# A change to a kernel

A Trainium2 kernel in raw Bass. Each change is traced through the code before it is run; then its result is given, and at the end why.

## The inputs

From the reference program:

~~~python
D_MODEL = 1024
BATCH = 1
SEQ = 256
DEPTH = 2
GRID_W = 64
CTX_LEN = 256
D_MIX = D_MODEL
HEAD_DIM = 64
ATT_W = D_MIX // 2
N_HEADS = ATT_W // HEAD_DIM
N_KV_HEADS = 2
GQA_GROUP = N_HEADS // N_KV_HEADS
KV_W = N_KV_HEADS * HEAD_DIM
CONV_W = D_MIX // 4
FOUR_W = D_MIX - ATT_W - CONV_W
FOUR_HEADS = 4
FOUR_HEAD_DIM = FOUR_W // FOUR_HEADS
CONV_K = 31
WINDOW = 128
BLOCK = 128
ROPE_BASE = 10000.0
EPS = 1e-6
NEG_INF = -1e30
SPLITS = (ATT_W, KV_W, KV_W, ATT_W, CONV_W, CONV_W, CONV_W, FOUR_W, FOUR_W)
IN_W = ATT_W + 2 * KV_W + ATT_W + 3 * CONV_W + 2 * FOUR_W
DEPTH_2 = 1
ROPE_THETA = 10000.0
RMS_EPS = 1e-6
Q_BLOCK = 128
A_HEADS = 8
A_KV_HEADS = 2
IDX_HEADS = 4
IDX_DIM = 64
TOPK_MAX = 256
B_PATTERNS = ((128, 1), (512, 4), (2048, 16))
B_N_GROUPS = 3
B_HEADS = 8
MEM_LEN = 256
M_HEADS = 4
M_HEAD_DIM = 128
BRANCH_WIDTH = 512
N_BRANCHES = 3
MOE_GROUPS = 4
EXPERTS_PER_GROUP = 4
N_EXPERTS = 16
MOE_TOPK = 2
EXPERT_HIDDEN = 512
IN_WIDTH = 6212
def setup_inputs(seed=0):
    out = dict(first_inputs(seed))
    for name, value in second_inputs(seed + 1).items():
        if name != "x":
            out[name + "_2"] = value
    return out
def setup_inputs(seed=0):
    import zlib
    import numpy as np
    out = dict(_drawn_inputs(seed))
    spreads = {}
    factors = {'attn_sink': 8.0,
     'conv_b': 3.333,
     'conv_ln_g': 4.75,
     'conv_ln_b': 3.989,
     'b_four': 4.503,
     'g_mem_2': 8.0,
     'b_gate_2': 2.725,
     'b_group_2': 29.84,
     'b_sub_2': 43.792,
     'g_final_2': 7.774,
     'g_ffn_2': 6.942}
    for name, (base, spread) in spreads.items():
        noise = np.random.default_rng([zlib.crc32(name.encode()), seed]).standard_normal(out[name].shape)
        drawn = base * np.exp(spread * noise) if base else spread * noise
        out[name] = jnp.asarray(drawn.astype(out[name].dtype))
    for name, factor in factors.items():
        out[name] = (out[name] * factor).astype(out[name].dtype)
    return out
~~~

## The kernel

This version passes the check below. Parts that the changes do not touch are left out, as marked.

~~~python
from contextlib import ExitStack
import numpy as np
import concourse.bass as bass
from concourse import mybir
ALU = mybir.AluOpType
ACT = mybir.ActivationFunctionType
AX = mybir.AxisListType
F32 = mybir.dt.float32
P = 128
D = 1024
KT = D // P
SEQ = 256
TT = SEQ // P
# ... lines 14 to 18 left out
N_EXP, EPG, TOPK = 16, 4, 64
NEG = -1e30
GONE = -3e38
EPS = 1e-6
CB, CA, KK, VV, QQ, FU, GA, GC, GF = 0, 2, 4, 5, 6, 10, 12, 16, 18
# ... lines 24 to 40 left out
ADA_BLOCKS = 4
# ... lines 42 to 54 left out
    bank = 1 if what == "ada" or x == GATES - 1 else 0
    before = [fill_of(0, *f)[0] for f in FILLS[0][:n - ADA_BLOCKS] if (f[0] == "ada") == bank]
# ... lines 57 to 65 left out
PAIRS = N_EXP // 2
N_UNITS = BASE + PAIRS * PAIR_UNITS
PLACES, RING_AT = 22, 13
AGAIN = PAIR_UNITS * (PAIRS - 2) + PLACES
CAP = 64
PASSES = SEQ // CAP
EC = PASSES * N_EXP + 2
COL = {}
_n = 0
for _name, _w in [("c", 16), ("b_ada0", 24), ("b_ada1", 24), ("norm_g0", 8), ("norm_g1", 8), ("final_g", 8),
                  ("g_mix", 8), ("g_mem", 8), ("g_ffn", 8), ("b_gate", 24),
                  ("conv_w0", 62), ("conv_w1", 62), ("conv_b0", 2), ("conv_b1", 2), ("ln_g0", 2), ("ln_g1", 2),
                  ("ln_b0", 2), ("ln_b1", 2), ("b_four0", 2), ("b_four1", 2), ("sink", 16), ("b_route", 40),
                  ("eps", 1), ("eps_eps", 1)]:
    COL[_name] = (_n, _n + _w)
    _n += _w
N_COL = _n
# ... lines 83 to 89 stand in the diff
N_C0 = _n
C1 = {}
_n = 0
for _name, _w in [("cos", 256), ("sin", 256), ("dft0", 256), ("dft1", 256), ("bc", 128), ("bs", 128),
                  ("band0", 512), ("band1", 512)]:
    C1[_name] = (_n, _n + _w)
    _n += _w
N_C1 = _n
# ... lines 98 to 104 left out
def constants():
    f = np.float32
    c0, c1, c2 = np.zeros((P, N_C0), f), np.zeros((P, N_C1), f), np.zeros((P, N_C2), f)
    i = np.arange(P)
    c0[:, slice(*C0["ident"])] = np.eye(P)
    c0[:, slice(*C0["ones_d"])] = 1.0 / D
    c0[:, slice(*C0["ones_c"])] = 1.0 / CONV_W
    c0[:, slice(*C0["tri"])] = np.concatenate([(i[:, None] < i[None, :]), np.ones((P, P))], 1)
# ... lines 113 to 119 stand in the diff
        d = i % 32
        freq = f(10000.0) ** (-np.arange(half, dtype=f) / f(half))
        ang = (pos_of[d // half][:, tok].astype(f) * freq[d % half][:, None]).astype(f)
        c[:, slice(*table["cos"])] = np.cos(ang)
        c[:, slice(*table["sin"])] = np.sin(ang) * np.where(i % HD < 32, -1, 1)[:, None]
    rope(c1, C1, 16, np.stack([tok // 64, tok % 64]))
    rope(c2, C2, 32, tok[None])
# ... lines 127 to 147 left out
def build(nc, w_stream, ada_in, x_in, mem_in, cols_in, wfour_in, wsmall_in, c0_in, c1_in, c2_in, gf_in, mv_kept, mem_kept, rows, out):
    ctx = ExitStack()
    with ctx:
        def sb(name, shape):
            return ctx.enter_context(nc.sbuf_tensor(name, shape, F32))
        def sem(name):
            return ctx.enter_context(nc.semaphore(name))
        ring = sb("ring", [P, SLOTS, UNIT, KT * P])
        X = sb("X", [P, 2, KT, SEQ])
        H = sb("H", [P, 2, KT, SEQ])
        PR = sb("PR", [P, 2 * IN1, SEQ])
        UN = sb("UN", [P, 4352])
        Y = sb("Y", [P, 16, SEQ])
        NB = sb("NB", [P, 2048])
        RS, RI, SA = (NB[:, n:n + 512] for n in (0, 512, 1024))
        RT = NB[:, 1536:2048].rearrange("p (b n) -> p b n", b=2)
        MOD = sb("MOD", [P, DEPTH, ADA, 2])
        MODF = MOD.rearrange("p l t s -> p (l t) s")
# ... lines 166 to 173 left out
        SQ = sb("SQ", [P, 2, 512])
        c0 = sb("c0", [P, N_C0])
# ... lines 176 to 182 left out
        wsmall = sb("wsmall", [P, KT, 24])
        NP = ctx.enter_context(nc.sbuf_tensor("NP", [P, 3], mybir.dt.int32))
        IW = sb("IW", [P, TT, 8])
        M8 = sb("M8", [P, TT, 8])
        RO = sb("RO", [P, 192])
        warm = sb("warm", [P, 24])
        CM = sb("CM", [P, TT, N_EXP])
        RV = sb("RV", [P, 2, TT])
# ... lines 191 to 197 left out
        CV = UN[:, 1144:2168].rearrange("p (t s n) -> p t s n", t=2, s=2)
        FT = UN[:, 2168:3192].rearrange("p (t n) -> p t n", t=4)
        VT = UN[:, 3192:3704].rearrange("p (t n) -> p t n", t=4)
# ... lines 201 to 210 left out
        MA = X1[:, 512:1024].rearrange("p (t n) -> p t n", t=TT)
        RL = X1[:, 1024:2048].rearrange("p (h n) -> p h n", h=4)
# ... lines 213 to 219 left out
        SEL = E1[:, 5632:5888].rearrange("p (t n) -> p t n", t=TT)
        PX = E1[:, 5888:5888 + TT * EC].rearrange("p (t n) -> p t n", t=TT)
        MK1 = E1[:, 6032:6064].rearrange("p (t n) -> p t n", t=TT)
        CN = E1[:, 6064:6072]
        SW = X1[:, 0:256].rearrange("p (t n) -> p t n", t=TT)
        SWT = X1[:, 256:512]
        XT = H[:, 0, :, :].rearrange("p k n -> p (k n)").rearrange("p (t n) -> p t n", t=TT)
# ... lines 227 to 239 stand in the diff
        Y1, X0, H1 = (x.rearrange("p k n -> p (k n)") for x in (Y, X[:, 0, :, :], H[:, 1, :, :]))
        ASIDE = {
            0: MORE[:, 0:2048], 1: UN[:, 0:2048], 2: UN[:, 2048:4096], 3: SP[:, 0:2048], 4: SP[:, 2048:4096], 5: SP[:, 4096:6144],
            6: E1[:, 6144:8192], 7: E1[:, 8192:10240], 8: CW[:, 0:2048], 9: CW[:, 2048:4096], 10: X1[:, 0:2048],
            11: Y1[:, 0:2048], 12: Y1[:, 2048:4096], 19: H1[:, 0:2048], 20: NB[:, 0:2048], 21: X0[:, 0:2048]}
        aside_in = {n: sem(f"aside_in{n}") for n in ASIDE}
        ADA0 = [x.rearrange("p (k n) -> p k n", n=512) for x in (
            Y1[:, 0:2048], Y1[:, 2048:4096], *(E1[:, a:a + 2048] for a in range(0, 10240, 2048)), MORE[:, 0:2048])]
        ada_landed = [sem(f"ada_landed{b}") for b in range(ADA_BLOCKS)]
        mem_first, mem_scaled, first_ms, first_root, m_inverse, mod_ready, open_ready, open_taken, mv_stored, mv_in = (
            sem(n) for n in ("mem_first", "mem_scaled", "first_ms", "first_root", "m_inverse", "mod_ready", "open_ready",
                             "open_taken", "mv_stored", "mv_in"))
        unit_in = [sem(f"unit_in{i}") for i in range(SLOTS)]
        unit_free = sem("unit_free")
        def place_of(n):
            place = n % PLACES
# ... lines 256 to 259 left out
        cols_in_s, c0_in_s, consts_in, c2_in_s, out_s = (
            sem(n) for n in ("cols_in", "c0_in", "consts_in", "c2_in", "out_stored"))
        gains_made, gains_root, mem_root, mem_normed, mem_stored, keys_in, keys_ready, keys_taken = (
            sem(n) for n in ("gains_made", "gains_root", "mem_root", "mem_normed", "mem_stored", "keys_in", "keys_ready",
                             "keys_taken"))
        x_in_s = [sem("x_in_lo"), sem("x_in_hi")]
        lin_ready, lin_taken = sem("lin_ready"), sem("lin_taken")
        aux_ready, aux_taken = sem("aux_ready"), sem("aux_taken")
        scores_ready, scores_taken = sem("scores_ready"), sem("scores_taken")
        bias_ready, probs_ready, sink_in = (sem(n) for n in ("bias_ready", "probs_ready", "sink_in"))
        fill_ready, fill_taken, gates_act, gated = (sem(n) for n in ("fill_ready", "fill_taken", "gates_act", "gated"))
        probs_scaled, gates_in = sem("probs_scaled"), sem("gates_in")
        silu_c, sinks_ready, pads_ready = sem("silu_c"), sem("sinks_ready"), sem("pads_ready")
        sq_ready, sq_added = sem("sq_ready"), sem("sq_added")
        dve_step = sem("dve_step")
        roped, conv_done, conv_sq, conv_norm, conv_act, four_even, four_odd = (
            sem(n) for n in ("roped", "conv_done", "conv_sq", "conv_norm", "conv_act", "four_even", "four_odd"))
        idx_mask, merged, gains_ready = sem("idx_mask"), sem("merged"), sem("gains_ready")
        NORMS = ["l0", "l1", "fin1", "mix"]
        ffn_in, ffn_scale, tk_ready, tk_in = (sem(n) for n in ("ffn_in", "ffn_scale", "tk_ready", "tk_in"))
        normed = {n: sem(f"normed_{n}") for n in NORMS}
        shifted = {n: sem(f"shifted_{n}") for n in ("l0", "l1")}
# ... lines 282 to 287 stand in the diff
        summed, squared, f_scale, f_rms, finished, f_inverse, gained, finished_lo = (
            sem(n) for n in ("summed", "squared", "f_scale", "f_rms", "finished", "f_inverse", "gained", "finished_lo"))
        (e_first, e_third, e_silu, e_hidden, e_turned, e_hid_in, e_gathered, e_te_in, e_y, e_y_lo, e_y_hi, e_sel, e_sw,
         e_swt, e_swt_in, e_out, pairs_in) = (sem(n) for n in (
             "e_first", "e_third", "e_silu", "e_hidden", "e_turned", "e_hid_in", "e_gathered", "e_te_in", "e_y", "e_y_lo",
             "e_y_hi", "e_sel", "e_sw", "e_swt", "e_swt_in", "e_out", "pairs_in"))
        def col(name, i=0, n=1):
            a = COL[name][0] + i
            return cols[:, a:a + n]
        def t0(name):
            return c0[:, slice(*C0[name])]
# ... lines 299 to 305 left out
        def item(q, ks, mask, vs, bank, scale, sink=None, to=None, qs=None):
# ... lines 307 to 345 left out
        first, scored_first, n, extra = {}, {}, 0, 0
# ... lines 347 to 355 left out
        turn = {}
# ... lines 357 to 360 left out
        def _(pe):
            mm, tr = nc.tensor.matmul, nc.tensor.transpose
            at = {"lin": 0, "aux": 0, "block": 0, "sq": 0, "owed": 0, "open": 0}
            def lin_bank(key=None):
                n = at["lin"]
                if n >= 2:
                    pe.wait_ge(lin_taken, n - 1)
                at["lin"] += 1
                if key is not None:
                    turn[key] = n
                return lin[n % 2]
            def aux_bank(key=None):
                n = at["aux"]
                if n >= 2:
                    pe.wait_ge(aux_taken, n - 1)
                at["aux"] += 1
                if key is not None:
                    turn[key] = n
                return aux[n % 2]
            def frees(m):
                if at["owed"]:
                    at["owed"] -= 1
                    m.then_inc(unit_free, 1)
# ... lines 384 to 397 left out
            def product(dst, rhs, wait_k=None, order=range(KT)):
                w = block_of_weights()
                for n, k in enumerate(order):
                    if wait_k:
                        wait_k(n)
                    m = mm(dst, w[:, k, :], rhs(k), start=n == 0, stop=n == KT - 1)
                    if n < KT - 1:
                        frees(m)
                return m
# ... lines 407 to 455 left out
            def projected_out(key, rhs, n, wait_k, order=range(KT)):
                for t in range(KT):
                    bank = aux_bank((*key, t))
                    product(bank[:, 0:n], rhs, wait_k if t == 0 else None, order).then_inc(aux_ready, 1)
# ... lines 460 to 609 left out
            for layer in range(DEPTH):
                L = f"l{layer}"
                ns = 2 if layer == 0 else 1
                for t in TILES1[4:] if layer == 0 else TILES1:
                    both = layer == 0 or t == KK
# ... lines 615 to 695 left out
            pe.wait_ge(lin_taken, turn["bv", 2, 1] + 1)
            pe.wait_ge(mv_in, 16)
            pe.wait_ge(aux_taken, turn["turn", ("in2", AV)] + 1)
            pe.wait_ge(idx_mask, 1)
            def gate(t, b):
                bank = lin_bank(("gate", t, b))
                product(bank[:, 0:SEQ], lambda k: H[:, 0, k, :]).then_inc(lin_ready, 1)
            def early_gate(i):
                if i in GATE_STEPS:
                    n = GATES_FROM + GATE_STEPS.index(i)
                    pe.wait_ge(fill_taken, n - 1)
                    product(sc[:, n % 2, 512:512 + SEQ], lambda k: H[:, 0, k, :]).then_inc(fill_ready, 1)
            attention("abm", early_gate)
            for mp in range(4):
                for n in range(max(EARLY, 6 * mp), 6 * mp + 6):
                    gate(*divmod(n, 3))
                if mp == 0:
                    turn["prefetch"] = at["block"] // UNIT + SLOTS
                    attended("abm")
                for b in range(3):
                    w = block_of_weights()
                    for i in range(2):
                        bank = aux_bank(("branch", 2 * mp + i, b))
                        for k in range(4):
                            m = mm(bank[:, 0:SEQ], w[:, 4 * i + k, :], Y[:, 4 * b + k, :], start=k == 0, stop=k == 3)
# ... lines 721 to 764 stand in the diff
                        for tt in range(TT):
                            a = 4 * half + k
                            m = mm(sc[:, 0, a * P:(a + 1) * P], TK[:, tt, a * P:(a + 1) * P], SEL[:, tt, :],
                                   start=tt == 0, stop=tt == TT - 1)
                    m.then_inc(e_gathered, 1)
            pe.wait_ge(tk_in, TT)
            pe.wait_ge(e_sel, 1)
            gather()
            pe.wait_ge(aux_taken, at["aux"])
            pe.wait_ge(lin_taken, at["lin"])
            assert at["owed"] == 0
            def experts(i, late=0, last=False):
                def unit(j):
                    n = PAIR_UNITS * (i if isinstance(i, int) else PAIRS - 1 if last else PAIRS - 2) + j
                    w, landed, rounds = place_of(n)
                    if not last:
                        pe.wait_ge(landed, 16 * (rounds + late))
                    elif n < AGAIN:
                        pe.wait_ge(landed, 16 * rounds)
                    else:
                        pe.wait_ge(landed, 16 * (rounds - 1) + 16 * late)
# ... lines 786 to 791 stand in the diff
                                c = slice(x * CAP, (x + 1) * CAP)
                                m = mm(bank[c, :], left[:, k, c], w[:, k % 2 * 2 + x, :], start=k == 0, stop=k == n_k - 1)
                                if x == 0 or k % 2 == 0:
                                    frees(m)
                                elif k < n_k - 1:
                                    m.then_inc(unit_free, 1)
                        if between and j == 0:
# ... lines 799 to 806 stand in the diff
                    pe.wait_ge(e_sw, 1)
                    for tt in range(TT):
                        m = tr(sc[:, 1, tt * P:(tt + 1) * P], SW[:, tt, :], t0("ident"))
                    m.then_inc(e_swt, 1)
                else:
                    pe.wait_ge(e_sel, i + 2)
                    gather([0])
# ... lines 814 to 817 left out
                for k in range(4):
                    m = tr(aux[0][:, k * P:(k + 1) * P], HS[:, k * P:(k + 1) * P], t0("ident"))
# ... lines 820 to 844 left out
        def _(sp):
# ... lines 846 to 862 left out
            with sp.Fori(1, full) as r:
                for slot in range(SLOTS):
                    sp.wait_ge(unit_free, SLOTS * r + slot - SLOTS + 1)
                    load(SLOTS * r + slot, slot)
            for u in range(SLOTS * full, turn["prefetch"]):
                sp.wait_ge(unit_free, u - SLOTS + 1)
                load(u, u % SLOTS)
            sp.wait_ge(aux_ready, V_TURN[first["abm"] + len(STAGES["abm"]) - 1] + 1)
            for n in range(RING_AT - 2):
                sp.dma_start(ASIDE[n], w_stream[BASE + n].rearrange("p b n -> p (b n)")).then_inc(aside_in[n], 16)
            again = turn["prefetch"] // SLOTS + 1
            for u in range(turn["prefetch"], min(head, SLOTS * again)):
                sp.wait_ge(unit_free, u - SLOTS + 1)
                load(u, u % SLOTS)
            with sp.Fori(again, head // SLOTS) as r:
                for slot in range(SLOTS):
                    sp.wait_ge(unit_free, SLOTS * r + slot - SLOTS + 1)
                    load(SLOTS * r + slot, slot)
            def load_expert(u, n):
                w, landed, _ = place_of(n)
                src = w_stream[u] if isinstance(u, int) else w_stream[bass.ds(u, 1)].rearrange("u p b n -> (u p) b n")
                sp.dma_start(w.rearrange("p (b n) -> p b n", b=UNIT), src).then_inc(landed, 16)
            for u in range(head // SLOTS * SLOTS, head):
                sp.wait_ge(unit_free, u - SLOTS + 1)
                load(u, u % SLOTS)
            sp.wait_ge(aux_ready, turn["branch", KT - 1, 2] + 1)
            for n in (RING_AT - 2, RING_AT - 1):
                load_expert(BASE + n, n)
            for n in range(RING_AT, RING_AT + SLOTS):
                sp.wait_ge(unit_free, BASE + n - RING_AT - SLOTS + 1)
# ... lines 893 to 899 stand in the diff
            for n in range(PLACES, AGAIN):
                sp.wait_ge(unit_free, BASE + n - PLACES + 1)
                load_expert(BASE + n, n)
            sp.wait_ge(pairs_in, 1)
            last_pair = sp.value_load(NP[0:1, 1:2], min_val=PAIRS - 1, max_val=PAIRS * PASSES - 1)
            with sp.If(last_pair > PAIRS - 1):
                with sp.Fori(PAIRS - 1, last_pair) as i:
                    for j in range(PAIR_UNITS):
                        sp.wait_ge(unit_free, BASE + PAIR_UNITS * (i - 1) + j + 1)
                        load_expert(BASE + PAIR_UNITS * (i % PAIRS) + j, PAIR_UNITS * (PAIRS - 2) + j)
            for n in range(AGAIN, PAIRS * PAIR_UNITS):
                sp.wait_ge(unit_free, BASE + PAIR_UNITS * (last_pair - 1) + n - AGAIN + 1)
                load_expert(BASE + n, n)
            for tt in range(TT):
                sp.wait_ge(finished, tt + 1)
                sp.wait_ge(finished_lo, tt + 1)
                sp.dma_start(out[tt], XT[:, tt, :]).then_inc(out_s, 16)
            sp.wait_ge(out_s, TT * 16)
        @block.scalar
        def _(act):
            fn = nc.scalar.activation
            at = {"lin": 0, "sq": 0, "warm": 0}
            def take():
                n = at["lin"]
                at["lin"] += 1
                act.wait_ge(lin_ready, n + 1)
                return lin[n % 2]
            ropes = [0]
            def half_turned(bank):
# ... lines 929 to 932 left out
                for q in range(4):
                    r = q ^ 1
                    to = RT[32 * q:32 * q + 32, n % 2, :]
                    if len(bank.shape) == 3:
                        ins = fn(to.rearrange("p (two i) -> p two i", two=TT), bank[32 * r:32 * r + 32, :, :], ACT.Copy)
                    else:
                        ins = fn(to, bank[32 * r:32 * r + 32, 0:SEQ], ACT.Copy)
# ... lines 940 to 1044 left out
            for layer in range(DEPTH):
# ... lines 1046 to 1056 left out
                for t in TILES1:
# ... lines 1058 to 1062 left out
                    if t == GF + 1:
                        act.wait_ge(mv_stored, 16)
                        act.wait_ge(mem_stored, 16)
                        for s in range(2):
                            for tt in range(TT):
                                x, bank = s * TT + tt, take()
                                ins = fn(VT[:, x, :], bank[:, 0:P], ACT.Copy)
                                if s < ns:
                                    ins = fn(FT[:, x, :], bank[:, P:384], ACT.Copy)
# ... lines 1072 to 1084 left out
                    ins = fn(P1[:, t, 0:n, :], bank, ACT.Sigmoid if t < CA else ACT.Copy)
                    if t in ROPED1:
                        ins = half_turned(bank)
# ... lines 1088 to 1129 left out
            for t in range(IN2):
                if t == AV:
                    fn(SQ[:, 0, 0:SEQ], take()[:, 0:SEQ], ACT.Copy).then_inc(lin_taken, 1)
                elif BV <= t < BV + 12:
                    if t % 4 < TT:
                        c = slice((t - BV) // 4 * 512, (t - BV) // 4 * 512 + 512)
                        fn(BVT[:, t % 4, c], take()[:, :], ACT.Copy).then_inc(lin_taken, 1)
                else:
# ... lines 1138 to 1140 left out
                    ins = fn(to, bank, ACT.Copy)
                    if t in ROPED2:
                        ins = half_turned(bank)
                    ins.then_inc(lin_taken, 1)
            def early_gate(i):
                if i in GATE_STEPS:
                    n = GATES_FROM + GATE_STEPS.index(i)
                    act.wait_ge(fill_ready, n + 1)
                    fn(GT(*divmod(n - GATES_FROM, 3)), sc[:, n % 2, 512:512 + SEQ], ACT.Copy).then_inc(fill_taken, 1)
            attention("abm", early_gate)
            act.wait_ge(fill_taken, GATES_FROM + EARLY)
            for t in range(KT):
                for b in range(3):
                    g = GT(t, b)
                    if 3 * t + b < EARLY:
                        fn(g, g, ACT.Sigmoid, bias=col("b_gate", b * KT + t)).then_inc(gates_in, 1)
                    else:
                        fn(g, take()[:, 0:SEQ], ACT.Sigmoid, bias=col("b_gate", b * KT + t)).then_inc(lin_taken, 1)
            warm_up(ACT.Sqrt)
            for k in range(KT):
                act.wait_ge(aux_taken, turn["out2", k] + 1)
                if k >= 2:
                    act.wait_ge(sq_added, (KT - 1) * at["sq"] + max(1, k - 2))
# ... lines 1164 to 1182 stand in the diff
                for half in halves:
                    act.wait_ge(e_gathered, 2 * n + half + 1)
                    fn(TE[:, 4 * half:4 * half + 4, :].rearrange("p k n -> p (k n)"), sc[:, 0, half * 512:(half + 1) * 512],
                       ACT.Copy).then_inc(e_te_in, 1)
            gathered(0)
            def experts(i, last=False):
                act.wait_ge(e_first, i + 1)
                fn(SG, lin[0][:, :], ACT.Silu).then_inc(e_silu, 1)
# ... lines 1191 to 1193 left out
                fn(HT.rearrange("p k n -> p (k n)"), aux[0][:, :], ACT.Copy).then_inc(e_hid_in, 1)
# ... lines 1195 to 1198 left out
                fn(YS[:, 0:512], aux[1][:, :], ACT.Copy).then_inc(e_y_lo, 1)
# ... lines 1200 to 1208 left out
            fn(YS[:, 512:1024], aux[0][:, :], ACT.Copy).then_inc(e_y_hi, 1)
# ... lines 1210 to 1245 left out
        def _(dve):
            v = nc.vector
            at = {"aux": 0, "step": 0, "sq": 0}
            def step(ins):
                at["step"] += 1
                ins.then_inc(dve_step, 1)
                return at["step"]
            def after(n):
                dve.wait_ge(dve_step, n)
            def take(key=None):
                n = at["aux"]
                assert key is None or turn[key] == n, (key, turn[key], n)
                at["aux"] += 1
                dve.wait_ge(aux_ready, n + 1)
                return aux[n % 2]
# ... lines 1261 to 1285 left out
            def modulation(chunk):
                bank = take(("mod", chunk)).rearrange("p (c j s) -> p c j s", c=4, j=ADA_BLOCKS)
                tiles = slice(16 * chunk, 16 * (chunk + 1))
                for s in range(2):
                    ins = v.tensor_tensor(MODF[:, tiles, s].rearrange("p (j c) -> p c j", c=4), bank[:, :, :, s],
# ... lines 1291 to 1356 left out
                        v.tensor_copy(it["to"], take()[:, 0:it["to"].shape[-1]]).then_inc(aux_taken, 1)
# ... lines 1358 to 1364 left out
            for layer in range(DEPTH):
# ... lines 1366 to 1408 left out
                def conv(n_taps):
                    for _ in range(min(n_taps, len(taps))):
# ... lines 1411 to 1413 left out
                        if k == 0:
                            ins = v.tensor_scalar(CV[:, t, 0:ns, :], u, w, col(f"conv_b{layer}", t), ALU.mult, ALU.add)
                        else:
                            ins = v.scalar_tensor_tensor(out=CV[:, t, 0:ns, :], in0=u, scalar=w, in1=CV[:, t, 0:ns, :],
# ... lines 1418 to 1430 left out
                for t in range(2):
                    ins = v.tensor_tensor(CV[:, t, 0:ns, :], CV[:, t, 0:ns, :], bank[:, 0:n].rearrange("p (s n) -> p s n", s=ns), ALU.subtract)
                ins.then_inc(aux_taken, 1)
                dve.wait_ge(aux_taken, at["aux"])
                for t in range(2):
                    ins = v.tensor_tensor(SQ[:, t, 0:n].rearrange("p (s n) -> p s n", s=ns), CV[:, t, 0:ns, :], CV[:, t, 0:ns, :], ALU.mult)
# ... lines 1437 to 1446 left out
                def conv_normed():
                    dve.wait_ge(lin_taken, turn[L, "var"] + 1)
                    after(step(v.reciprocal(RI[:, 0:n], RS[:, 0:n])))
                    for t in range(2):
                        ins = v.tensor_tensor(CV[:, t, 0:ns, :], CV[:, t, 0:ns, :], RI[:, 0:n].rearrange("p (s n) -> p s n", s=ns), ALU.mult)
# ... lines 1452 to 1471 left out
                for t in range(KT):
                    bank = take((L, "out", t))
                    for s in range(ns):
                        ins = v.scalar_tensor_tensor(out=X[:, s, t, :], in0=bank[:, s * SEQ:(s + 1) * SEQ],
# ... lines 1476 to 1489 left out
            for t in range(IN2):
# ... lines 1491 to 1495 left out
                    v.tensor_copy(AVT[:, :, :], take(("turn", ("in2", AV)))[:, 0:SEQ].rearrange("p (t n) -> p t n", t=TT)).then_inc(aux_taken, 1)
# ... lines 1497 to 1499 left out
                if t == BQ + 1:
                    rounds = []
                    for tt in range(TT):
# ... lines 1503 to 1505 left out
                        for h in range(4):
                            a = h % 2 * 512 + h // 2 * w
                            ins = v.tensor_scalar(RL[:, h, 0:w], sc[:, s % 2, a:a + w], 0.0, IW[:, tt, h:h + 1], ALU.max, ALU.mult)
# ... lines 1509 to 1521 left out
                if t == BQ + 1 + TOPK // 8:
                    for tt in range(TT):
                        w = P * (tt + 1)
                        after(step(v.tensor_scalar(MA[:, tt, 0:w], DS[:, tt, 0:w], GONE, NEG, ALU.not_equal, ALU.mult)))
                        ins = v.tensor_tensor(MA[:, tt, 0:w], MA[:, tt, 0:w], t2(f"causal{tt}"), ALU.add)
                        if tt == 0:
                            step(ins)
                    ins.then_inc(idx_mask, 1)
                    dve.wait_ge(idx_mask, 1)
            attention("abm")
            for mp in range(4):
                for b in range(3):
                    for t in (2 * mp, 2 * mp + 1):
                        if 3 * t + b >= EARLY:
                            dve.wait_ge(lin_taken, turn["gate", t, b] + 1)
# ... lines 1537 to 1539 left out
                        v.tensor_tensor(g, take(("branch", t, b))[:, 0:SEQ], g, ALU.mult).then_inc(aux_taken, 1)
                dve.wait_ge(aux_taken, at["aux"])
                for t in (2 * mp, 2 * mp + 1):
                    n = step(v.tensor_tensor(GT(t, 0), GT(t, 0), GT(t, 1), ALU.add))
                after(n)
                for t in (2 * mp, 2 * mp + 1):
                    v.tensor_tensor(H[:, 1, t, :], GT(t, 0), GT(t, 2), ALU.add).then_inc(merged, 1)
            def link(ins):
                after(step(ins))
            dve.wait_ge(merged, KT)
            step(v.memset(PX[:, :, :], -1.0))
            v.memset(CX[:, :, :], 0.0).then_inc(rows_stored, 1)
            for t in range(KT):
                v.tensor_tensor(X[:, 0, t, :], take(("out2", t))[:, 0:SEQ], X[:, 0, t, :], ALU.add).then_inc(aux_taken, 1)
# ... lines 1554 to 1605 stand in the diff
                link(v.tensor_copy(CX[:, :, c], CM[:, :, :]))
            def slots(dst, n, weight, done):
                for tt in range(TT):
                    for x in range(2):
                        w = CX[:, tt, bass.ds(2 * n + x, 1)] if weight else None
# ... lines 1611 to 1624 stand in the diff
            flat, by_tile = "p t n -> p (t n)", "p (t n) -> p t n"
            place, taken, cm = (x.rearrange(flat) for x in (RF["place"], MK1, CM))
            link(v.tensor_scalar(RW[:, 0, :], place, float(CAP), None, ALU.is_gt))
            for n in range(2, PASSES):
                link(v.scalar_tensor_tensor(out=RW[:, n - 1, :], in0=place, scalar=float(CAP * n), in1=RW[:, n - 2, :],
                                            op0=ALU.is_gt, op1=ALU.add))
            link(v.scalar_tensor_tensor(out=RW[:, 3, :], in0=RW[:, PASSES - 2, :], scalar=float(CAP * (N_EXP - 1)), in1=place,
                                        op0=ALU.mult, op1=ALU.add))
            link(v.tensor_tensor(RW[:, 3, :], RW[:, 3, :], t0("first_row"), ALU.add))
            link(v.tensor_tensor(RW[:, 3, :], RW[:, 3, :], taken, ALU.mult))
# ... lines 1635 to 1717 left out
def kernel(**inputs):
# ... lines 1719 to 1746 left out
    first = [np.concatenate([a["w_ada"][0][:, m * D + 256 * b:m * D + 256 * b + 256] for m in range(2)], 1) for b in range(ADA_BLOCKS)]
# ... lines 1748 to 1761 left out
    for e in range(0, N_EXP, 2):
        w1, w3, w2 = (a[name][0, e:e + 2] for name in ("w1_2", "w3_2", "w2_2"))
# ... lines 1764 to 1771 left out
    for name, key in (("g_mix", "g_mix_2"), ("g_mem", "g_mem_2"), ("g_ffn", "g_ffn_2"), ("b_gate", "b_gate_2")):
# ... lines 1773 to 1782 left out
    b_route = np.concatenate([a["b_group_2"][0], a["b_sub_2"][0].reshape(16)])
    put("b_route", np.broadcast_to(np.tile(b_route, 2)[None], (P, 40)))
# ... lines 1785 to 1791 left out
    c0, c1, c2 = constants()
# ... lines 1793 to 1807 left out
~~~

## The check

Each version is built for the chip and then run in the instruction-level simulator with its race detector on. The run must end, and the outputs must be finite and agree with the reference within bounds. A version can fail by a data race, a semaphore race, a deadlock, NaN or inf, wrong values, a read of memory that it has not written, or a refusal by the build. The simulator fills memory that was never written with NaN and refuses most reads of bytes that still belong to an earlier tile.

## Change 1, to the kernel above

~~~diff
--- before.py
+++ after.py
@@ -83,7 +83,7 @@
 C0 = {}
 _n = 0
 for _name, _w in [("ident", 128), ("ones_d", 128), ("ones_c", 128), ("tri", 256), ("iota", CAP), ("caps", PASSES - 1), ("fold", 2),
-                  ("restart", 8),
+                  ("restart", 4 * EPG * TT),
                   ("first_row", 32)]:
     C0[_name] = (_n, _n + _w)
     _n += _w
@@ -113,7 +113,7 @@
     c0[:, slice(*C0["iota"])] = np.arange(CAP)
     c0[:, slice(*C0["caps"])] = CAP * np.arange(1, PASSES)
     c0[:, slice(*C0["fold"])] = i[:, None] % 32 == np.arange(2)
-    c0[:, slice(*C0["restart"])] = np.arange(8) % EPG > 0
+    c0[:, slice(*C0["restart"])] = np.arange(4 * EPG * TT) % EPG > 0
     c0[:, slice(*C0["first_row"])] = np.tile(CAP * np.arange(N_EXP) - 1, TT)
     tok = np.arange(SEQ)
     def rope(c, table, half, pos_of):
@@ -227,13 +227,15 @@
         YG = [Y.rearrange("p t n -> p (t n)")[:, q * D:(q + 1) * D] for q in range(4)]
         XG = YG[2].rearrange("p (t n) -> p t n", t=TT)
         GAIN = SQ.rearrange("p b n -> p (b n)")
-        RF, n = {}, 0
-        for name, w in (("logits", 20), ("of_group", 16), ("place", 16), ("d", 5), ("e", 5), ("group", 4), ("sub", 4),
-                        ("first", 4), ("rest", 4), ("second", 4), ("is_max", 4), ("count", 4), ("top_g", 1), ("top_1", 1),
-                        ("top_2", 1), ("sum", 1), ("w1", 1), ("w2", 1)):
-            RF[name] = RO[:, n:n + TT * w].rearrange("p (t n) -> p t n", t=TT)
-            n += TT * w
-        RF["of_group"] = RF["of_group"].rearrange("p t (g e) -> p t g e", g=4)
+        RF = {}
+        for whole, tiles in ((RO, (("logits", 20), ("place", 16), ("weight1", 16), ("weight2", 16), ("d", 5), ("e", 5), ("gap", 4),
+                                   ("group", 4), ("is_top_g", 4), ("count_g", 4), ("top_g", 1), ("sum", 1))),
+                             (UN[:, 4096:4352], (("is_top", 16), ("count", 16), ("first", 16), ("rest", 16), ("second", 16),
+                                                 ("both", 16), ("top_1", 4), ("top_2", 4), ("w1", 1), ("w2", 1)))):
+            n = 0
+            for name, w in tiles:
+                RF[name] = whole[:, n:n + TT * w].rearrange("p (t n) -> p t n", t=TT)
+                n += TT * w
         lin = [ctx.enter_context(nc.psum_tensor(f"lin{i}", [P, 512], F32)) for i in range(2)]
         aux = [ctx.enter_context(nc.psum_tensor(f"aux{i}", [P, 512], F32)) for i in range(2)]
         sc = ctx.enter_context(nc.psum_tensor("sc", [P, 2, 1024], F32))
@@ -282,6 +284,8 @@
         four_ready, four_taken = sem("four_ready"), sem("four_taken")
         shifted_x, sc_zeroed = sem("shifted_x"), sem("sc_zeroed")
         route_a, route_b, places_from = sem("route_logits"), sem("route_exp"), sem("places_from")
+        ffn_ms, ffn_root, logits_ready, logits_taken = (
+            sem(n) for n in ("ffn_ms", "ffn_root", "logits_ready", "logits_taken"))
         rows_cleared, rows_in, rows_stored, gain_in, shares_in = (
             sem(n) for n in ("rows_cleared", "rows_in", "rows_stored", "gain_in", "shares_in"))
         row_in = [sem(f"row_in{q}") for q in range(4)]
@@ -721,44 +725,60 @@
                             if k < 3:
                                 frees(m)
                         m.then_inc(aux_ready, 1)
-            projected_out(("out2",), lambda k: H[:, 1, k, :], SEQ, lambda n: pe.wait_ge(merged, n + 1))
+            def logits_step(k):
+                pe.wait_ge(ffn_in, k + 1)
+                for tt in range(TT):
+                    m = mm(lin[tt][:, 0:20], H[:, 0, k, tt * P:(tt + 1) * P], wsmall[:, k, 0:20], start=k == 0, stop=k == KT - 1)
+                    if k == KT - 1:
+                        m.then_inc(logits_ready, 1)
+                return m
+            pe.wait_ge(lin_taken, at["lin"])
+            for t in range(KT):
+                bank = aux_bank(("out2", t))
+                product(bank[:, 0:SEQ], lambda k: H[:, 1, k, :],
+                        (lambda n: pe.wait_ge(merged, n + 1)) if t == 0 else None).then_inc(aux_ready, 1)
+                if t >= 2:
+                    logits_step(t - 2)
             at["owed"] = 1
+            frees(logits_step(KT - 2))
+            logits_step(KT - 1)
+            at["sq"] += 1
+            pe.wait_ge(sq_added, (KT - 1) * at["sq"])
+            for x in range(TT):
+                m = mm(sc[:, 1, x:x + 1], SA[:, x * P:(x + 1) * P], t0("ones_d")[:, 0:1], start=True, stop=True)
+            m.then_inc(ffn_ms, 1)
+            def blank(key):
+                mm(aux[turn[key] % 2][:, 0:256], t0("ident"), t0("tri"), start=True, stop=True)
             for tt in range(TT):
-                bank = aux_bank(("logits", tt))
-                for k in range(KT):
-                    pe.wait_ge(ffn_in, k + 1)
-                    m = mm(bank[:, 0:20], H[:, 0, k, tt * P:(tt + 1) * P], wsmall[:, k, 0:20], start=k == 0, stop=k == KT - 1)
-                    if tt + k == 0:
-                        frees(m)
-                m.then_inc(aux_ready, 1)
-                if tt == 0:
-                    bank = lin_bank("ffn")
-                    at["sq"] += 1
-                    pe.wait_ge(sq_added, (KT - 1) * at["sq"])
-                    for x in range(TT):
-                        m = mm(bank[:, x:x + 1], SA[:, x * P:(x + 1) * P], t0("ones_d")[:, 0:1], start=True, stop=True)
-                    m.then_inc(lin_ready, 1)
-            for tt in range(TT):
+                if tt:
+                    pe.wait_ge(ffn_root, 1)
                 for k in range(KT):
                     m = tr(sc[:, tt, k * P:(k + 1) * P], H[:, 0, k, tt * P:(tt + 1) * P], t0("ident"))
                 m.then_inc(tk_ready, 1)
+            pe.wait_ge(aux_taken, turn["out2", KT - 1] + 1)
+            blank(("out2", KT - 1))
             def residual(tt):
                 for half in range(2):
                     bank = lin_bank()
                     for k in range(4):
                         m = tr(bank[:, k * P:(k + 1) * P], X[:, 0, 4 * half + k, tt * P:(tt + 1) * P], t0("ident"))
                     m.then_inc(lin_ready, 1)
+            pe.wait_ge(logits_taken, TT)
             residual(0)
             pe.wait_ge(places_from, 1)
             bank = aux_bank("places")
             one, before = t0("tri")[:, P:2 * P], t0("tri")[:, 0:P]
             mm(bank[:, 0:16], before, MK1[:, 0, :], start=True, stop=True)
             mm(bank[:, 16:32], before, MK1[:, 1, :], start=True, stop=False)
-            mm(bank[:, 16:32], one, MK1[:, 0, :], start=False, stop=True)
-            mm(bank[:, 32:48], one, MK1[:, 0, :], start=True, stop=False)
-            mm(bank[:, 32:48], one, MK1[:, 1, :], start=False, stop=True).then_inc(aux_ready, 1)
+            mm(bank[:, 16:32], one, MK1[:, 0, :], start=False, stop=True).then_inc(aux_ready, 1)
+            bank = aux_bank("counts")
+            for tt in range(TT):
+                m = mm(bank[:, 0:16], one, MK1[:, tt, :], start=tt == 0, stop=tt == 1)
+            m.then_inc(aux_ready, 1)
             residual(1)
             turn["residual"] = at["lin"]
+            pe.wait_ge(aux_taken, turn["places"] + 1)
+            blank("places")
             def gather(halves=(0, 1)):
                 for half in halves:
                     for k in range(4):
@@ -786,6 +806,8 @@
                     return w.rearrange("p (k n) -> p k n", n=512)
                 def both(bank, left, n_k, j0, done, between=None):
                     for j in range(n_k // 2):
+                        if done is e_first and j % 2 == 0:
+                            pe.wait_ge(e_te_in, 2 * i + j // 2 + 1)
                         w = unit(j0 + j)
                         for k in (2 * j, 2 * j + 1):
                             for x in range(2):
@@ -799,8 +821,6 @@
                             between()
                     at["owed"] += 1
                     m.then_inc(done, 1)
-                for half in range(2):
-                    pe.wait_ge(e_te_in, 2 * i + half + 1)
                 both(lin[0], TE, KT, 0, e_first)
                 both(lin[1], TE, KT, 4, e_third)
                 if last:
@@ -893,7 +913,7 @@
                 load_expert(BASE + n, n)
             sp.wait_ge(aux_ready, turn["out2", KT - 1] + 1)
             load_expert(BASE + PLACES - 3, PLACES - 3)
-            sp.wait_ge(lin_ready, turn["ffn"] + 1)
+            sp.wait_ge(ffn_ms, 1)
             load_expert(BASE + PLACES - 2, PLACES - 2)
             sp.wait_ge(lin_ready, turn["residual"])
             load_expert(BASE + PLACES - 1, PLACES - 1)
@@ -1164,19 +1184,21 @@
                 fn(SQ[:, k % 2, 0:SEQ], X[:, 0, k, :], ACT.Square).then_inc(sq_ready, 1)
                 fn(H[:, 0, k, :], X[:, 0, k, :], ACT.Copy, scale=col("g_ffn", k)).then_inc(ffn_in, 1)
             at["sq"] += 1
-            fn(RV[:, 0, :], take()[:, 0:TT], ACT.Sqrt, bias=col("eps")).then_inc(lin_taken, 1)
+            act.wait_ge(ffn_ms, 1)
+            fn(RV[:, 0, :], sc[:, 1, 0:TT], ACT.Sqrt, bias=col("eps")).then_inc(ffn_root, 1)
             warm_up(ACT.Exp)
             act.wait_ge(ffn_scale, 1)
             for tt in range(TT):
                 act.wait_ge(tk_ready, tt + 1)
                 fn(TK[:, tt, :], sc[:, tt, :], ACT.Copy, scale=RV[:, 1, tt:tt + 1]).then_inc(tk_in, 1)
-            act.wait_ge(route_a, 1)
-            fn(RF["e"], RF["d"], ACT.Exp).then_inc(route_b, 1)
             act.dma_start(GAIN, gf_in).then_inc(gain_in, 16)
             act.wait_ge(rows_cleared, 16 * (PASSES * PAIRS // 4 - 1))
             for tt in range(TT):
                 for half in range(2):
                     fn(XT[:, tt, half * 512:(half + 1) * 512], take()[:, :], ACT.Copy).then_inc(lin_taken, 1)
+                if tt == 0:
+                    act.wait_ge(route_a, 1)
+                    fn(RF["e"], RF["d"], ACT.Exp).then_inc(route_b, 1)
             act.wait_ge(pairs_in, 1)
             last_pair = act.value_load(NP[0:1, 1:2], min_val=PAIRS - 1, max_val=PAIRS * PASSES - 1)
             def gathered(n, halves=(0, 1)):
@@ -1554,52 +1576,82 @@
                 add_squares([t - 1], 1)
             add_squares([KT - 1], 1)
             dve.wait_ge(aux_taken, at["aux"])
-            dve.wait_ge(lin_taken, turn["ffn"] + 1)
+            dve.wait_ge(ffn_root, 1)
             v.reciprocal(RV[:, 1, :], RV[:, 0, :]).then_inc(ffn_scale, 1)
             dve.wait_ge(ffn_scale, 1)
+            dve.wait_ge(logits_ready, TT)
             for tt in range(TT):
-                v.scalar_tensor_tensor(out=RF["logits"][:, tt, :], in0=take(("logits", tt))[:, 0:20], scalar=RV[:, 1, tt:tt + 1],
-                                       in1=col("b_route", 0, 20), op0=ALU.mult, op1=ALU.add).then_inc(aux_taken, 1)
+                v.scalar_tensor_tensor(out=RF["logits"][:, tt, :], in0=lin[tt][:, 0:20], scalar=RV[:, 1, tt:tt + 1],
+                                       in1=col("b_route", 0, 20), op0=ALU.mult, op1=ALU.add).then_inc(logits_taken, 1)
+            dve.wait_ge(logits_taken, TT)
+            four, each, flat = [P, TT, 4], [P, TT, 4, EPG], "p t n -> p (t n)"
+            def by_group(x):
+                return x.rearrange("p t (g e) -> p t g e", g=4)
+            def over_group(x):
+                return x.rearrange("p t (g o) -> p t g o", o=1).broadcast_to(each)
+            groups, subs = RF["logits"][:, :, 0:4], by_group(RF["logits"][:, :, 4:20])
+            is_top, r_rest = (by_group(RF[name]) for name in ("is_top", "rest"))
+            restart, count = t0("restart"), RF["count"].rearrange(flat)
+            n_s = step(v.tensor_reduce(RF["top_1"], subs, AX.X, ALU.max))
+            n_g = step(v.tensor_reduce(RF["top_g"], groups, AX.X, ALU.max))
+            after(n_s)
+            n_s = step(v.tensor_tensor(is_top, subs, over_group(RF["top_1"]), ALU.is_ge))
+            after(n_g)
+            n_g = step(v.tensor_tensor(RF["is_top_g"], groups, RF["top_g"].broadcast_to(four), ALU.is_ge))
+            after(n_s)
+            n_s = step(v.tensor_tensor_scan(count, restart, RF["is_top"].rearrange(flat), 0.0, ALU.mult, ALU.add))
+            after(n_g)
+            n_g = step(v.tensor_tensor_scan(RF["count_g"].rearrange(flat), restart[:, 0:4 * TT], RF["is_top_g"].rearrange(flat), 0.0,
+                                            ALU.mult, ALU.add))
+            after(n_s)
+            n_s = step(v.scalar_tensor_tensor(out=RF["first"].rearrange(flat), in0=count, scalar=1.0, in1=RF["is_top"].rearrange(flat),
+                                              op0=ALU.is_le, op1=ALU.mult))
+            after(n_g)
+            n_g = step(v.scalar_tensor_tensor(out=RF["group"], in0=RF["count_g"], scalar=1.0, in1=RF["is_top_g"], op0=ALU.is_le, op1=ALU.mult))
+            after(n_s)
+            n_s = step(v.scalar_tensor_tensor(out=RF["rest"], in0=RF["first"], scalar=NEG, in1=RF["logits"][:, :, 4:20], op0=ALU.mult, op1=ALU.add))
+            step(v.tensor_tensor(RF["d"][:, :, 0:4], groups, RF["top_g"].broadcast_to(four), ALU.subtract))
+            after(n_s)
+            link(v.tensor_reduce(RF["top_2"], r_rest, AX.X, ALU.max))
+            n_s = step(v.tensor_tensor(is_top, r_rest, over_group(RF["top_2"]), ALU.is_ge))
+            n_g = step(v.tensor_tensor(RF["gap"], RF["top_2"], RF["top_1"], ALU.subtract))
+            after(n_s)
+            n_s = step(v.tensor_tensor_scan(count, restart, RF["is_top"].rearrange(flat), 0.0, ALU.mult, ALU.add))
+            after(n_g)
+            n_g = step(v.tensor_tensor(RF["gap"], RF["gap"], RF["group"], ALU.mult))
+            after(n_s)
+            n_s = step(v.scalar_tensor_tensor(out=RF["second"].rearrange(flat), in0=count, scalar=1.0, in1=RF["is_top"].rearrange(flat),
+                                              op0=ALU.is_le, op1=ALU.mult))
+            after(n_g)
+            v.tensor_reduce(RF["d"][:, :, 4:5], RF["gap"], AX.X, ALU.add).then_inc(route_a, 1)
+            after(n_s)
+            link(v.tensor_tensor(RF["both"], RF["first"], RF["second"], ALU.add))
+            v.tensor_tensor(by_group(MK1), by_group(RF["both"]), over_group(RF["group"]), ALU.mult).then_inc(places_from, 1)
+            dve.wait_ge(places_from, 1)
+            v.scalar_tensor_tensor(out=RF["place"], in0=take("places")[:, 0:32].rearrange("p (t n) -> p t n", t=TT), scalar=1.0,
+                                   in1=MK1, op0=ALU.add, op1=ALU.mult).then_inc(aux_taken, 1)
             dve.wait_ge(aux_taken, at["aux"])
-            four = [P, TT, 4]
-            def first_max(out_, x, top):
-                link(v.tensor_reduce(top, x, AX.X, ALU.max))
-                link(v.tensor_tensor(RF["is_max"], x, top.broadcast_to(four), ALU.is_ge))
-                flat = "p t n -> p (t n)"
-                link(v.tensor_tensor_scan(RF["count"].rearrange(flat), t0("restart"), RF["is_max"].rearrange(flat), 0.0,
-                                          ALU.mult, ALU.add))
-                link(v.scalar_tensor_tensor(out=out_, in0=RF["count"], scalar=1.0, in1=RF["is_max"], op0=ALU.is_le, op1=ALU.mult))
-            groups = RF["logits"][:, :, 0:4]
-            subs = RF["logits"][:, :, 4:20].rearrange("p t (g e) -> p t g e", g=4)
-            first_max(RF["group"], groups, RF["top_g"])
-            step(v.tensor_tensor(RF["d"][:, :, 0:4], groups, RF["top_g"].broadcast_to(four), ALU.subtract))
-            link(v.tensor_tensor(RF["of_group"], subs, RF["group"].rearrange("p t (g o) -> p t g o", o=1).broadcast_to([P, TT, 4, 4]),
-                                 ALU.mult))
-            link(v.tensor_reduce(RF["sub"], RF["of_group"].rearrange("p t g e -> p t e g"), AX.X, ALU.add))
-            first_max(RF["first"], RF["sub"], RF["top_1"])
-            link(v.scalar_tensor_tensor(out=RF["rest"], in0=RF["first"], scalar=NEG, in1=RF["sub"], op0=ALU.mult, op1=ALU.add))
-            first_max(RF["second"], RF["rest"], RF["top_2"])
-            v.tensor_tensor(RF["d"][:, :, 4:5], RF["top_2"], RF["top_1"], ALU.subtract).then_inc(route_a, 1)
+            for tt in range(TT):
+                for x in range(2):
+                    ins = v.tensor_scalar(SEL[:, tt, x * CAP:(x + 1) * CAP], t0("iota"), 1.0, RF["place"][:, tt, x:x + 1], ALU.add, ALU.is_equal)
+            ins.then_inc(e_sel, 1)
+            v.tensor_reduce(CN[:, 0:1], take("counts")[:, 0:16], AX.X, ALU.max).then_inc(aux_taken, 1)
+            dve.wait_ge(aux_taken, at["aux"])
+            link(v.tensor_scalar(CN[:, 1:PASSES], t0("caps"), CN[:, 0:1], float(PAIRS), ALU.is_lt, ALU.mult))
+            link(v.tensor_reduce(CN[:, 4:5], CN[:, 1:PASSES], AX.X, ALU.add))
+            step(v.tensor_scalar(NP[:, 0:1], CN[:, 4:5], float(PAIRS), None, ALU.add))
+            step(v.tensor_scalar(NP[:, 2:3], CN[:, 4:5], 1.0, None, ALU.add))
+            v.tensor_scalar(NP[:, 1:2], CN[:, 4:5], float(PAIRS - 1), None, ALU.add).then_inc(pairs_in, 1)
             dve.wait_ge(route_b, 1)
             e2 = RF["e"][:, :, 4:5]
             link(v.tensor_reduce(RF["sum"], RF["e"][:, :, 0:4], AX.X, ALU.add))
             link(v.scalar_tensor_tensor(out=RF["sum"], in0=e2, scalar=1.0, in1=RF["sum"], op0=ALU.add, op1=ALU.mult))
             link(v.reciprocal(RF["w1"], RF["sum"]))
-            step(v.tensor_tensor(RF["first"], RF["first"], RF["w1"].broadcast_to(four), ALU.mult))
+            step(v.tensor_tensor(RF["weight1"], RF["first"], RF["w1"].broadcast_to([P, TT, N_EXP]), ALU.mult))
             link(v.tensor_tensor(RF["w2"], RF["w1"], e2, ALU.mult))
-            link(v.tensor_tensor(RF["second"], RF["second"], RF["w2"].broadcast_to(four), ALU.mult))
-            link(v.tensor_tensor(RF["first"], RF["first"], RF["second"], ALU.add))
-            link(v.tensor_tensor(CM.rearrange("p t (g e) -> p t g e", g=4),
-                                 RF["group"].rearrange("p t (g o) -> p t g o", o=1).broadcast_to([P, TT, 4, 4]),
-                                 RF["first"].rearrange("p t (o e) -> p t o e", o=1).broadcast_to([P, TT, 4, 4]), ALU.mult))
-            v.tensor_scalar(MK1.rearrange("p t n -> p (t n)"), CM.rearrange("p t n -> p (t n)"), 0.0, None,
-                            ALU.is_gt).then_inc(places_from, 1)
-            bank = take("places")
-            dve.wait_ge(places_from, 1)
-            step(v.tensor_reduce(CN[:, 0:1], bank[:, 32:48], AX.X, ALU.max))
-            v.scalar_tensor_tensor(out=RF["place"], in0=bank[:, 0:32].rearrange("p (t n) -> p t n", t=TT), scalar=1.0,
-                                   in1=MK1, op0=ALU.add, op1=ALU.mult).then_inc(aux_taken, 1)
-            dve.wait_ge(aux_taken, at["aux"])
+            link(v.tensor_tensor(RF["weight2"], RF["second"], RF["w2"].broadcast_to([P, TT, N_EXP]), ALU.mult))
+            link(v.tensor_tensor(RF["both"], RF["weight1"], RF["weight2"], ALU.add))
+            link(v.tensor_tensor(by_group(CM), by_group(RF["both"]), over_group(RF["group"]), ALU.mult))
             def places(n):
                 c = slice(N_EXP * n, N_EXP * (n + 1))
                 step(v.tensor_scalar(PX[:, :, c], RF["place"], float(-1 - CAP * n), None, ALU.add))
@@ -1611,14 +1663,7 @@
                         ins = v.tensor_scalar(dst[:, tt, x * CAP:(x + 1) * CAP], t0("iota"), PX[:, tt, bass.ds(2 * n + x, 1)], w,
                                               ALU.is_equal, *([ALU.mult] if weight else []))
                 ins.then_inc(done, 1)
-            places(0)
-            slots(SEL, 0, False, e_sel)
-            link(v.tensor_scalar(CN[:, 1:PASSES], t0("caps"), CN[:, 0:1], float(PAIRS), ALU.is_lt, ALU.mult))
-            link(v.tensor_reduce(CN[:, 4:5], CN[:, 1:PASSES], AX.X, ALU.add))
-            step(v.tensor_scalar(NP[:, 0:1], CN[:, 4:5], float(PAIRS), None, ALU.add))
-            step(v.tensor_scalar(NP[:, 2:3], CN[:, 4:5], 1.0, None, ALU.add))
-            v.tensor_scalar(NP[:, 1:2], CN[:, 4:5], float(PAIRS - 1), None, ALU.add).then_inc(pairs_in, 1)
-            for n in range(1, PASSES):
+            for n in range(PASSES):
                 places(n)
             dve.wait_ge(pairs_in, 1)
             last_pair = dve.value_load(NP[0:1, 1:2], min_val=PAIRS - 1, max_val=PAIRS * PASSES - 1)
~~~

### Trace

1. Hunks in order.
   - `restart` widens from 8 to `4 * EPG * TT` = 32 columns, and its host data follows.
   - `RF` is re-laid over `RO` and `UN[:, 4096:4352]`.
   - New semaphores are `ffn_ms`, `ffn_root`, `logits_ready` and `logits_taken`.
   - PE: logits accumulate in `lin[tt]` between the out2 products; the mean square goes to `sc[:, 1, 0:2]`; `blank` is added; places and counts use separate aux banks.
   - PE experts: the `e_te_in` waits move into `both`.
   - SP waits on `ffn_ms`.
   - ACT: the root reads `sc`, and the exp moves after residual 0.
   - DVE: routing is rewritten over 16 columns, `SEL` is built from `place`, and `places(0)` joins the loop.

2. Layout. `RO`: 20+16+16+16+5+5+4+4+4+4+1+1 = 96, times TT = 192, exactly `[P, 192]`. `UN` part: 6·16+4+4+1+1 = 106, times 2 = 212 of 256. `ASIDE[2]` ends at column 4096, so that weight DMA does not touch it. Other views of the UN tail, and the homes of `CX` and `RW`, are in lines left out; the printed lines show no overlap. c0 grows by 24 floats, 96 bytes per partition; the total cannot be formed.

3. Does lin hold anything when logits start? `pe.wait_ge(lin_taken, at["lin"])` waits for every gate bank to be read. Each tt has its own bank, `start=k == 0`, and the interleaved products go to aux, so no zero region is cleared mid-group. Later `pe.wait_ge(logits_taken, TT)` stands before `residual(0)`, and DVE gives two increments. Closed there.

4. Can the interleave deadlock? At t=2, product 2 is issued, then `logits_step(0)` needs ffn_in 1; ACT k=0 needs only out2 0 taken. At t=4, `logits_step(2)` needs ACT k=2, which needs one square addition; DVE adds square 1 after taking out2 2. At t=7, `logits_step(5)` needs k=5, hence three additions, available once out2 4 is taken. Steps 6 and 7 follow with all products issued. No cycle.

5. Unit releases. `at["owed"] = 1` and then `frees(logits_step(KT - 2))` attaches one increment to the tt=1, k=6 matmul, which carries no other increment. It comes after the last out2 matmul in PE order, and matmuls complete in order. The owed count returns to 0.

6. Mean square. The PE waits for all seven additions, then writes `sc[:, 1, 0:1]` and `1:2`; each is a single start/stop matmul, so the second clearing bits harms nothing. The tt=0 transposes fill `sc[:, 0]`, other banks. The tt=1 transposes would overwrite the value: `if tt: pe.wait_ge(ffn_root, 1)` holds them until ACT has read it. ACT waits ffn_ms, DVE waits ffn_root, then ffn_scale lets ACT copy TK. ACT reading banks 0-1 while PE writes 2-3 is no collision; the Trainium skill's PSUM page makes bank × quadrant the unit.

7. Counts on lin and aux. `lin_bank("ffn")` and ACT's `take()` vanish together, so parities agree. SP's `wait_ge(ffn_ms, 1)` still follows the last read of `SA` before NB is loaded. On aux, out2 7 is n, places n+1, counts n+2. DVE takes in that order: out2, places, counts. Logits takes are gone from both sides.

8. `blank`. The first waits for out2 7 taken and writes that same bank; the counts bank reuses it later in PE order. The second waits `turn["places"] + 1`, while DVE may read counts, the other bank. Operands are a 128-column identity and 256-column tri. Harmless.

9. Order on PE after logits: residual(0), places_from, places, counts, residual(1), aux_taken. ACT takes residual(0), waits route_a, then takes residual(1). DVE posts route_a before places_from and waits route_b only after pairs_in. No edge returns to an earlier instruction.

10. `GAIN` is SQ, and its DMA no longer follows route_a. Could DVE still be reading squares? ACT has passed `act.wait_ge(ffn_scale, 1)`, which follows ffn_root, ffn_ms and all of sq_added. That closes it. XT writes over `H[:, 0]` follow tk_ready 2, behind every logits matmul and transpose.

11. DVE routing by relative step. 1 top_1; 2 top_g; 3 is_top after 1; 4 is_top_g after 2; 5 count after 3; 6 count_g after 4; 7 first after 5; 8 group after 6; 9 rest after 7; 10 d[0:4]; 11 top_2 after 9, linked. 12 rewrites is_top, whose reader 7 is complete. 13 gap; 14 count after 12; 15 gap·group after 13, with 8 complete; 16 second after 14; d[4] after 15; 17 both after 16, linked; MK1. Every read-after-write has a wait. ACT reads d after route_a, and step 10 was covered by the link at 11.

12. Shapes. `top_1` is [P,2,4] from [P,2,4,4]. The flat scan is 32 long with restart zero at 0,4,...,28; the group scan uses its first 8. `over_group` broadcasts [P,2,4,1] to [P,2,4,4]. No instruction takes two PSUM inputs.

13. Values. `first` and `second` are one-hot in each group; the NEG term removes first from rest. `gap * group`, summed, gives top_2 - top_1 of the chosen group. MK1 is 0 or 1, as the old `is_gt` result was. Weights: w1 = 1/(sum·(1+e2)), w2 = w1·e2, then CM = both·group. `both` is rewritten after places_from was waited on. Same mathematics as before.

14. SEL. Formerly iota equals place-1, now iota+1 equals place. An untaken token has place 0 and iota+1 starts at 1, so no match; place above 64 matches nothing. `aux_taken` is waited on before place is read. `places(0)` still runs before `slots` for the SW weights, after CM is linked.

15. Counts: two matmuls, start at tt=0, stop at tt=1, over an all-ones block, give totals in 16 columns. CN column 0 is their maximum, waited on before the caps comparison. The pairs formula is unchanged.

16. Experts. For e_first, j=0 waits 2i+1 and uses k 0..3; j=2 waits 2i+2 and uses k 4..7. ACT's half h fills `TE[:, 4h:4h+4]`, so it matches. Does the earlier write of `lin[0]` race with the previous Silu? ACT starts each pair with that Silu and is in order, and PE consumed e_hidden and e_hid_in results before finishing the pair. `lin[1]` still comes after both waits. The exact ACT placement of the next gathered call is partly left out.

17. Weighing. No fault appears in the printed lines. The riskiest new access is the mean square in `sc[:, 1]`, closed by `pe.wait_ge(ffn_root, 1)`; next is the logits in lin, closed by `pe.wait_ge(logits_taken, TT)`. The residual doubt is the unseen use of the UN tail. The forecast is a pass.

Verdict before the run: it passes the check (chance of passing: 82 in 100).

### Result

The version passed the check. It also gave the right result on a Trainium2 chip.

## Why change 1 passed

A near version failed with a semaphore race:

~~~text
SemaphoreRace: Activation (I-5402) increments semaphore 153:lin_taken from 189 to 190 and is not ordered after DVE (I-7567)'s wait for it >= 189, which can be met by DVE (I-7565) (incremented it to 189) and also by this update: on hardware the wait may pass after either.
~~~

From that version to this one (the hunks that bear on the fault; 4 others are left out):

~~~diff
--- before.py
+++ after.py
@@ -285,5 +285,6 @@
         shifted_x, sc_zeroed = sem("shifted_x"), sem("sc_zeroed")
         route_a, route_b, places_from = sem("route_logits"), sem("route_exp"), sem("places_from")
-        ffn_ms, ffn_root, ranks_ready = (sem(n) for n in ("ffn_ms", "ffn_root", "ranks_ready"))
+        ffn_ms, ffn_root, logits_ready, logits_taken = (
+            sem(n) for n in ("ffn_ms", "ffn_root", "logits_ready", "logits_taken"))
         rows_cleared, rows_in, rows_stored, gain_in, shares_in = (
             sem(n) for n in ("rows_cleared", "rows_in", "rows_stored", "gain_in", "shares_in"))
@@ -725,12 +726,12 @@
                                 frees(m)
                         m.then_inc(aux_ready, 1)
-            logits = [lin_bank(("logits", tt)) for tt in range(TT)]
             def logits_step(k):
                 pe.wait_ge(ffn_in, k + 1)
                 for tt in range(TT):
-                    m = mm(logits[tt][:, 0:20], H[:, 0, k, tt * P:(tt + 1) * P], wsmall[:, k, 0:20], start=k == 0, stop=k == KT - 1)
+                    m = mm(lin[tt][:, 0:20], H[:, 0, k, tt * P:(tt + 1) * P], wsmall[:, k, 0:20], start=k == 0, stop=k == KT - 1)
                     if k == KT - 1:
-                        m.then_inc(lin_ready, 1)
+                        m.then_inc(logits_ready, 1)
                 return m
+            pe.wait_ge(lin_taken, at["lin"])
             for t in range(KT):
                 bank = aux_bank(("out2", t))
@@ -763,4 +764,5 @@
                         m = tr(bank[:, k * P:(k + 1) * P], X[:, 0, 4 * half + k, tt * P:(tt + 1) * P], t0("ident"))
                     m.then_inc(lin_ready, 1)
+            pe.wait_ge(logits_taken, TT)
             residual(0)
             pe.wait_ge(places_from, 1)
@@ -1190,5 +1194,4 @@
             act.dma_start(GAIN, gf_in).then_inc(gain_in, 16)
             act.wait_ge(rows_cleared, 16 * (PASSES * PAIRS // 4 - 1))
-            at["lin"] += TT
             for tt in range(TT):
                 for half in range(2):
@@ -1577,9 +1580,9 @@
             v.reciprocal(RV[:, 1, :], RV[:, 0, :]).then_inc(ffn_scale, 1)
             dve.wait_ge(ffn_scale, 1)
-            dve.wait_ge(lin_ready, turn["logits", TT - 1] + 1)
+            dve.wait_ge(logits_ready, TT)
             for tt in range(TT):
-                v.scalar_tensor_tensor(out=RF["logits"][:, tt, :], in0=lin[turn["logits", tt] % 2][:, 0:20], scalar=RV[:, 1, tt:tt + 1],
-                                       in1=col("b_route", 0, 20), op0=ALU.mult, op1=ALU.add).then_inc(lin_taken, 1)
-            dve.wait_ge(lin_taken, turn["logits", TT - 1] + 1)
+                v.scalar_tensor_tensor(out=RF["logits"][:, tt, :], in0=lin[tt][:, 0:20], scalar=RV[:, 1, tt:tt + 1],
+                                       in1=col("b_route", 0, 20), op0=ALU.mult, op1=ALU.add).then_inc(logits_taken, 1)
+            dve.wait_ge(logits_taken, TT)
             four, each, flat = [P, TT, 4], [P, TT, 4, EPG], "p t n -> p (t n)"
             def by_group(x):
~~~

The weak spot is the router logits, which now live in `lin[0]` and `lin[1]` and are read by DVE, while the residual transposes that reuse those banks are read by ACT. The passing version gives DVE's reads their own counter, `.then_inc(logits_taken, 1)`, and holds PE with `pe.wait_ge(logits_taken, TT)` before `residual(0)`. The gate reads were settled earlier by `pe.wait_ge(lin_taken, at["lin"])`.

The near version counted the DVE reads on `lin_taken`. Its second logits read raises it to 189, the value DVE waits for. With logits turns 187 and 188, the first residual bank has n = 189, and `pe.wait_ge(lin_taken, n - 1)` asks only for 188: one logits read. PE can then fill that bank and ACT can post its own `lin_taken` increment while the second DVE read is open. Either engine's increment can therefore meet DVE's wait for 189, as the message says of Activation I-5402 and DVE I-7565. That I-5402 is the first residual copy is likely.

The rule comes from the message: a wait must not be met by an increment that it did not count and that is ordered neither after the wait nor after the increments that the wait counted. Early use of the second logits row on a chip was not run.

The trace in hindsight. Step 3 decided it: it found that all earlier lin reads are awaited, then that `pe.wait_ge(logits_taken, TT)` stands before `residual(0)`. It argued bank reuse only; it did not ask which engines increment `lin_taken`, the fault of the near version. Step 17 ranked the mean square in `sc` above that access, though the near run failed on the lin side.

The RO sum is 192, the UN part 212, and the out2, places and counts turns alternate banks as said. Steps 2, 4 and 16 rest partly on left-out lines: the other UN views, DVE's square additions and ACT's next gathered call. The pass settles those doubts for the simulator, and the chip run gave the right result.

To carry over. When a second engine begins to read banks of an existing rotation, check which engines increment the "taken" semaphore. Check too that the next bank request waits for all the new reader's reads, since a wait for n - 1 leaves one open.
